# A change to a kernel

A Trainium2 kernel in raw Bass. Each change is traced through the code before it is run; then its result is given, and at the end why.

## The inputs

From the reference program:

~~~python
D_MODEL = 1024
BATCH = 1
SEQ = 512
DEPTH = 2
CHUNK = 64
QBLOCK = 128
EPS = 1e-6
ADA_STD = 0.2
D_FF = 4 * D_MODEL
MIX_A = D_MODEL // 2
POOL_WINDOWS = (2, 4, 8, 16)
POOL_GROUPS = len(POOL_WINDOWS)
POOL_CH = MIX_A // POOL_GROUPS
MIX_B = D_MODEL - MIX_A
SSM_GROUP = 16
SSM_GROUPS = MIX_B // SSM_GROUP
SSM_STATE = 64
DT_MIN = 1e-3
DT_MAX = 1e-1
HEAD_DIM = 64
C_HEADS = (D_MODEL // 2) // HEAD_DIM
D_HEADS = (D_MODEL // 2) // HEAD_DIM
C_W = C_HEADS * HEAD_DIM
D_W = D_HEADS * HEAD_DIM
IDX_HEADS = 8
IDX_DIM = 64
IDX_SCALE = (IDX_HEADS ** -0.5) * (IDX_DIM ** -0.5)
TOPK_MAX = 256
IN_CD_WIDTHS = (C_W, C_W, C_W, IDX_HEADS * IDX_DIM, IDX_DIM, IDX_HEADS, D_W, D_W, D_W)
IN_CD = sum(IN_CD_WIDTHS)
N_EVEN = (DEPTH + 1) // 2
N_ODD = DEPTH // 2
kernel_name = "hybrid_pool_s5_dsa_stickbreak_trunk"
_drawn_inputs = setup_inputs
def setup_inputs(seed: int = 0) -> dict:
    key = jax.random.key(seed)
    ks = jax.random.split(key, 26)
    f32 = jnp.float32
    nrm = lambda k, shape, s: jax.random.normal(k, shape, f32) * s
    D = D_MODEL
    G, P, C = SSM_GROUPS, SSM_STATE, SSM_GROUP
    return {
        "x": nrm(ks[0], (BATCH, SEQ, D), 1.0),
        "c": nrm(ks[1], (BATCH, D), 1.0),
        "norm_g": 1.0 + nrm(ks[2], (DEPTH, 2, D), 0.1),
        "ada_w": nrm(ks[3], (DEPTH, 2, D, 3 * D), ADA_STD * D ** -0.5),
        "ada_b": nrm(ks[4], (DEPTH, 2, 3 * D), 0.01),
        "mlp_w1": nrm(ks[5], (DEPTH, D, D_FF), D ** -0.5),
        "mlp_w2": nrm(ks[6], (DEPTH, D_FF, D), D_FF ** -0.5),
        "ab_w_in": nrm(ks[7], (N_EVEN, D, MIX_A + MIX_B), D ** -0.5),
        "ab_w_out": nrm(ks[8], (N_EVEN, MIX_A + MIX_B, D), (MIX_A + MIX_B) ** -0.5),
        "pool_w": nrm(ks[9], (N_EVEN, POOL_GROUPS, POOL_CH, POOL_CH), POOL_CH ** -0.5),
        "pool_scale": 1.0 + nrm(ks[10], (N_EVEN, MIX_A), 0.1),
        "ssm_lam_re": -0.5 + nrm(ks[11], (N_EVEN, G, P), 0.01),
        "ssm_lam_im": jnp.pi * jnp.arange(P, dtype=f32) + nrm(ks[12], (N_EVEN, G, P), 0.01),
        "ssm_log_dt": jax.random.uniform(ks[13], (N_EVEN, G), f32, math.log(DT_MIN), math.log(DT_MAX)),
        "ssm_b_re": nrm(ks[14], (N_EVEN, G, P, C), (2 * C) ** -0.5),
        "ssm_b_im": nrm(ks[15], (N_EVEN, G, P, C), (2 * C) ** -0.5),
        "ssm_c_re": nrm(ks[16], (N_EVEN, G, C, P), (2 * P) ** -0.5),
        "ssm_c_im": nrm(ks[17], (N_EVEN, G, C, P), (2 * P) ** -0.5),
        "ssm_d": nrm(ks[18], (N_EVEN, MIX_B), 1.0),
        "glu_w": nrm(ks[19], (N_EVEN, MIX_B, MIX_B), MIX_B ** -0.5),
        "glu_b": nrm(ks[20], (N_EVEN, MIX_B), 0.01),
        "cd_w_in": nrm(ks[21], (N_ODD, D, IN_CD), D ** -0.5),
        "cd_w_out": nrm(ks[22], (N_ODD, C_W + D_W, D), (C_W + D_W) ** -0.5),
        "final_g": 1.0 + nrm(ks[23], (D,), 0.1),
    }
def setup_inputs(seed=0):
    import zlib
    import numpy as np
    out = dict(_drawn_inputs(seed))
    spreads = {}
    factors = {'ssm_lam_re': 64.0,
     'ssm_b_re': 3.076,
     'ssm_b_im': 3.373,
     'ssm_c_re': 3.248,
     'ssm_c_im': 3.056,
     'glu_b': 25.979}
    for name, (base, spread) in spreads.items():
        noise = np.random.default_rng([zlib.crc32(name.encode()), seed]).standard_normal(out[name].shape)
        drawn = base * np.exp(spread * noise) if base else spread * noise
        out[name] = __import__('jax').numpy.asarray(drawn.astype(out[name].dtype))
    for name, factor in factors.items():
        out[name] = (out[name] * factor).astype(out[name].dtype)
    return out
~~~

## The kernel

This version passes the check below. Parts that the changes do not touch are left out, as marked.

~~~python
import math
import concourse.bass as bass
from concourse import mybir
ALU = mybir.AluOpType
ACT = mybir.ActivationFunctionType
F32 = mybir.dt.float32
F32R = mybir.dt.float32r
I32 = mybir.dt.int32
AX_X = mybir.AxisListType.X
P = 128
D = 1024
L = 512
KC = D // P
NB = L // P
FF = 4 * D
SQ = KC - 1
SLOT = 256
QUARTERS = 4
QT = FF // QUARTERS // P
EPS = 1e-6
CHUNK = 64
HALF = D // 2
G, S, C = 32, 64, 16
RUN = P // C
NRUN = L // RUN
GT = G // 2
WINDOWS = (2, 4, 8, 16)
PAD = 16
H, HD = 8, 64
TOPK = 128
IDX_SCALE = (8 ** -0.5) * (64 ** -0.5)
SLOPES = [2.0 ** (-8.0 * (h + 1) / H) for h in range(H)]
UNSEEN = -1.0e30
TAKEN = -3.0e38
FAR = 1.0e30
ADA_Q = 3 * D // 4
ADA_RING = 3
ADA_FIRST = 10
def trunk(nc, x, c, norm_g, ada_w, ada_b, mlp_w1, mlp_w2, ab_w_in, ab_w_out, pool_w, pool_scale,
          ssm_lam_re, ssm_lam_im, ssm_log_dt, ssm_b_re, ssm_b_im, ssm_c_re, ssm_c_im, ssm_d,
          glu_w, glu_b, cd_w_in, cd_w_out, final_g, out):
    cursor = [(nc.sbuf_base + 63) // 64 * 64]
    def place(name, shape, dt=F32, offset=None):
        size = 4 * math.prod(shape[1:])
        if offset is None:
            offset = cursor[0]
            cursor[0] += (size + 31) // 32 * 32
        return nc.alloc_sbuf_tensor_at(name, shape, dt, offset=offset)
    xT = place("xT", [P, KC, L])
    h_at = cursor[0]
# ... lines 51 to 77 left out
    def lay(at, name, shape, dt=F32):
        t = place(name, shape, dt, offset=at[0])
        at[0] += (4 * math.prod(shape[1:]) + 31) // 32 * 32
        return t
    ada_first = place("ada_first", [P, ADA_FIRST, ADA_Q], F32, offset=w_at)
    at = [h_at]
# ... lines 84 to 92 left out
    at = [arena]
    f_at = arena
# ... lines 95 to 97 left out
    g_re = lay(at, "g_re", [P, GT, RUN + 1, C])
    g_ni = lay(at, "g_ni", [P, GT, RUN + 1, C])
    toep = lay(at, "toep", [P, G, P])
    e_at = at[0]
    e_re = lay(at, "e_re", [P, GT, P])
    e_im = lay(at, "e_im", [P, GT, P])
    u_at = at[0]
    u_run = lay(at, "u_run", [P, G, NRUN])
    rot_c = lay(at, "rot_c", [P, GT, NRUN])
    rot_s = lay(at, "rot_s", [P, GT, NRUN])
    assert at[0] <= nc.sbuf_usable_end, (at[0], nc.sbuf_usable_end)
    at = [f_at]
    ub = lay(at, "ub", [P, 4, RUN, NRUN])
    kr = place("kr", [2 * C, GT, P], F32, offset=at[0])
    ua = lay(at, "ua", [P, 4, L + PAD])
    at = [f_at]
    b_re = lay(at, "b_re", [P, GT, 2, NRUN])
    b_im = place("b_im", [P, GT, 2, NRUN], F32, offset=h_at + 4 * KC * L + 2 * KC * L)
    y_act = place("y_act", [P, 4, L], F32, offset=f_at)
    at = [e_at]
    s_re = lay(at, "s_re", [P, GT, NRUN])
    s_im = lay(at, "s_im", [P, GT, NRUN])
    s_t1 = lay(at, "s_t1", [P, GT, NRUN])
    s_t2 = lay(at, "s_t2", [P, GT, NRUN])
    sq_x = place("sq_x", [P, 4, L], F32, offset=e_at + 8192)
    f_tmp = place("f_tmp", [P, GT, RUN, C], F32, offset=e_at)
    y_run = place("y_run", [P, G, NRUN], F32, offset=e_at)
    at = [e_at]
    yg_hi = lay(at, "yg_hi", [P, 4, L], F32R)
    yg_lo = lay(at, "yg_lo", [P, 4, L], F32R)
    y_t = place("y_t", [P, 4, L], F32, offset=u_at)
    gate_t = place("gate_t", [P, 4, L], F32, offset=u_at)
    cat_f = place("cat_f", [P, 4, L], F32, offset=u_at + 8192)
    at = [u_at]
    pw_re = lay(at, "pw_re", [P, GT, RUN + 1])
    pw_im = lay(at, "pw_im", [P, GT, RUN + 1])
    pw_ni = lay(at, "pw_ni", [P, GT, RUN + 1])
    cb = [lay(at, f"cb{i}", [P, GT, C]) for i in range(2)]
    bb = [lay(at, f"bb{i}", [P, GT, C]) for i in range(2)]
    assert at[0] <= u_at + 8192
    at = [u_at + 8192]
# ... lines 139 to 144 left out
    at = [arena]
# ... lines 146 to 149 left out
    at = [arena]
# ... lines 151 to 162 left out
    at = [idx_at]
# ... lines 164 to 172 left out
    def probs(step, i):
        if step % 2:
            return probs_b[:, p_at[i]:p_at[i] + (i + 1) * P]
        return work[i][:, 0:(i + 1) * P]
    y_out = place("y_out", [P, NB, D], F32, offset=arena)
    psum = nc.alloc_psum_tensor("psum", [P, 8 * L], F32)
    bank = [psum[:, i * L:(i + 1) * L] for i in range(8)]
    u_dram = nc.dram_tensor("u_scratch", (HALF, L), F32, kind="Internal").ap()
    y_dram = nc.dram_tensor("y_scratch", (HALF, L), F32, kind="Internal").ap()
    def sem(name):
        return nc.alloc_semaphore(name)
    def cols(w, c0, n=SLOT):
        return w.rearrange("(k p) n -> p k n", p=P)[:, :, c0:c0 + n]
    slots = []
    AB_IN = len(slots)
    slots += [cols(ab_w_in[0], c0) for c0 in (HALF, HALF + SLOT, 0, SLOT)]
    GLU = len(slots)
    slots += [glu_w[0].rearrange("(k p) n -> p k n", p=P)]
    AB_OUT = len(slots)
    slots += [cols(ab_w_out[0], c0) for c0 in range(0, D, SLOT)]
    MLP = [len(slots)]
    slots += [None] * (8 * QUARTERS)
    CD_IN = len(slots)
    CD = dict(qc=0, kc=512, vc=1024, qi=1536, ki=2048, wi=2112, qd=2120, kd=2632, vd=3144)
# ... lines 197 to 199 left out
        for half in range(1 if name == "ki" else 2):
            cd_slots.append((name, half))
            slots.append(None if name == "ki" else cols(cd_w_in[0], CD[name] + half * SLOT))
    KI = CD_IN + cd_slots.index(("ki", 0))
    CD_OUT = len(slots)
# ... lines 205 to 207 left out
    NSLOT = len(slots)
    INDEX = [(i, h) for i in range(1, NB) for h in range(8)]
    INDEX_GROUP = 4
    index_first = CD_IN + cd_slots.index(("qd", 0))
    def index_group(n, r):
        at_ = 2 * (n - index_first) + r
        if at_ < 0:
            return range(0)
        return range(min(at_ * INDEX_GROUP, len(INDEX)), min((at_ + 1) * INDEX_GROUP, len(INDEX)))
# ... lines 217 to 226 left out
    first_tile, drains = [], []
# ... lines 228 to 238 left out
    tile_done = sem("tile_done")
# ... lines 240 to 287 left out
    u_out = sem("u_out")
# ... lines 289 to 292 left out
    x_squared = sem("x_squared")
    sq_ready = sem("sq_ready")
    u_in = sem("u_in")
    ua_pad = sem("ua_pad")
    pooled = sem("pooled")
    pool_ps = sem("pool_ps")
    inj_ps = sem("inj_ps")
    inj_read = sem("inj_read")
    states = sem("states")
    y_ps = sem("y_ps")
    y_copied = sem("y_copied")
    y_out_s = [sem(f"y_out{i}") for i in range(2)]
    y_in = [sem(f"y_in{i}") for i in range(2)]
    gelu_hi = sem("gelu_hi")
    gelu_lo = sem("gelu_lo")
    cat_mid = sem("cat_mid")
    cat_hi = sem("cat_hi")
    cat_ready = sem("cat_ready")
    l1_consts = sem("l1_consts")
    wi_ps = sem("wi_ps")
    wi_ready = sem("wi_ready")
    idx_ps = sem("idx_ps")
    idx_rel = sem("idx_rel")
    idx_acc = sem("idx_acc")
    dsel_ready = sem("dsel_ready")
# ... lines 318 to 339 left out
    out_done = sem("out_done")
    def w1_src(layer, q, i):
        return mlp_w1[layer].rearrange("(k p) n -> p k n", p=P)[
            :, :, bass.ds(q * (FF // QUARTERS) + i * SLOT, SLOT)]
    def w2_src(layer, q, i):
        v = mlp_w2[layer].rearrange("(k p) n -> p k n", p=P)
        return v[:, bass.ds(q * QT, QT), i * SLOT:(i + 1) * SLOT]
    ADA_STEPS = 8 * 4
    ADA_EARLY = 8 * 3
    ADA_PE = 8
    def ada_src(a, qt, k):
        return ada_w[a // 2, a % 2, k * P:(k + 1) * P, bass.ds(qt * ADA_Q, ADA_Q)]
    block = nc.Block()
    block.__enter__()
    @block.sync
    def _(sp):
        def rows(v):
            return v.rearrange("(r c) -> r c", c=P)
        sp.dma_start(raw_b[16:32, :], ssm_lam_re[0].rearrange("(t g) p -> t (g p)", g=2)).then_inc(small_in, 16)
        sp.dma_start(raw_b[32:48, :], ssm_lam_im[0].rearrange("(t g) p -> t (g p)", g=2)).then_inc(small_in, 16)
        sp.dma_start(raw_b[0:8, :], rows(final_g)).then_inc(small_in, 16)
        sp.dma_start(raw_b[8:12, :], rows(pool_scale[0])).then_inc(small_in, 16)
        sp.dma_start(raw_b[12:16, :], rows(glu_b[0])).then_inc(small_in, 16)
        def load(n, src, q=None):
            if n >= 2:
                sp.wait_ge(lo_ready, n - 1 + (0 if q is None else 8 * q))
            dst = raw[n % 2][:, :, :]
            if n == GLU:
                dst = dst.rearrange("p a b -> p (a b)").rearrange("p (k n) -> p k n", k=4)
            sp.dma_start(dst, src).then_inc(raw_in[n % 2], 16)
# ... lines 370 to 382 left out
        ada_next = [0]
        def more_ada(count):
            for _ in range(count):
                load_ada(ada_next[0])
                ada_next[0] += 1
# ... lines 388 to 396 left out
        for m in range(RUN):
            for g2 in range(2):
                sp.dma_start(
                    toep[m * C:(m + 1) * C, :, :].rearrange("c (t g) n -> c g t n", g=2)[
                        :, g2, :, (RUN - 1 - m) * C:],
                    kr[g2 * C:(g2 + 1) * C, :, 0:(m + 1) * C]).then_inc(toep_in, 16)
        load(3, slots[3])
        more_ada(ADA_RING)
# ... lines 405 to 416 left out
        def quarter(layer, q):
            n0 = MLP[layer]
            for i in range(8):
                load(n0 + i, w1_src(layer, q, i) if i < 4 else w2_src(layer, q, i - 4), q)
                if layer == 0:
                    for e in (2 * i, 2 * i + 1):
                        sp.wait_ge(ada_used, 2 * ADA_STEPS - ADA_PE - 16 + e + 1 + 16 * q)
                        sp.dma_start(ada_l1_ring[:, e, :], ada_src(2 + e // 8, q, e % 8))\
                          .then_inc(ada_l1[i], 16)
# ... lines 426 to 443 left out
    def _(pool):
        def own(ins):
            pool_n[0] += 1
            ins.then_inc(pool_own, 1)
        def settle():
            pool.wait_ge(pool_own, pool_n[0])
# ... lines 450 to 456 left out
        pool.tensor_copy(recip[:, :], small[:, 0:PAD].bitcast(I32)).then_inc(consts, 1)
        pool.memset(toep[:, :, :], 0.0).then_inc(toep_zero, 1)
        squares = [0]
        def square_tile(k, wait):
            wait()
            if squares[0]:
                pool.wait_ge(sumsq_ready, squares[0])
            if k == 0:
                ins = pool.tensor_tensor(sumsq[:, :], xT[:, k, :], xT[:, k, :], ALU.mult)
            else:
                own(pool.tensor_tensor(work[3][:, 0:L], xT[:, k, :], xT[:, k, :], ALU.mult))
                settle()
                ins = pool.tensor_tensor(sumsq[:, :], sumsq[:, :], work[3][:, 0:L], ALU.add)
            ins.then_inc(sumsq_ready, 1)
            squares[0] += 1
        pool.wait_ge(powers, 1)
        pool.wait_ge(c_ready, 1)
        def bc(c_t):
            return c_t[:, :, :].unsqueeze(2).to_broadcast([P, GT, RUN + 1, C])
        def bp(p_t):
            return p_t[:, :, :].unsqueeze(3).to_broadcast([P, GT, RUN + 1, C])
        def tt(o, a, b, op):
            own(pool.tensor_tensor(o, a, b, op))
            settle()
# ... lines 481 to 488 left out
        def normalise():
            norms[0] += 1
            pool.wait_ge(rstd_ready, norms[0])
            for k in range(KC):
                if k >= 2:
                    pool.wait_ge(h_ready, 8 * (norms[0] - 1) + k - 1)
                pool.tensor_tensor(work[k % 2][:, 0:L], xT[:, k, :], rstd[:, :], ALU.mult)\
                    .then_inc(xn_ready, 1)
# ... lines 497 to 501 left out
        for ct in range(4):
            pool.wait_ge(act_drain, drains[first_tile[AB_IN + 2] + ct][1])
            if ct:
                pool.wait_ge(pooled, ct)
            u = ua[:, ct, :]
            src, step = u, 1
            for r in range(ct + 1):
                settle()
                dst = work[r % 2][:, :]
                own(pool.tensor_tensor(dst[:, PAD:], src[:, PAD:], src[:, PAD - step:PAD + L - step],
                                       ALU.add))
                src, step = dst, 2 * step
            win = WINDOWS[ct]
            settle()
            own(pool.tensor_tensor(src[:, PAD:PAD + win], src[:, PAD:PAD + win], recip[:, 0:win],
                                   ALU.mult))
            own(pool.tensor_scalar(src[:, PAD + win:], src[:, PAD + win:], 1.0 / win, None, ALU.mult))
            settle()
            pool.tensor_tensor(u[:, PAD:], src[:, PAD:], u[:, PAD:], ALU.subtract).then_inc(pooled, 1)
        for k in range(SQ):
            d = drains[first_tile[AB_OUT] + k]
            square_tile(k, lambda: pool.wait_ge(dve_drain, d[1]))
        normalise()
        def quarter(layer, q):
            t0 = first_tile[MLP[layer]]
            base_sq, base_own = squares[0], pool_n[0]
            for i in range(8):
                if i >= 4:
                    for r in range(2):
                        k = (i - 4) * 2 + r
                        if k == SQ:
                            continue
# ... lines 534 to 537 left out
                        else:
# ... lines 539 to 541 left out
                            ins = pool.tensor_tensor(sumsq[:, :], sumsq[:, :], work[3][:, 0:L], ALU.add)
                        ins.then_inc(sumsq_ready, 1)
        def mlp(layer):
            with pool.Fori(0, QUARTERS) as q:
                quarter(layer, q)
            squares[0] += SQ * QUARTERS
            pool_n[0] += (SQ - 1) * QUARTERS
        mlp(0)
        pool.wait_ge(tile_done, first_tile[CD_IN])
        own(pool.memset(tri[:, :], 1.0))
        own(pool.iota(dist[:, :].bitcast(I32), pattern=[[-1, L]], base=L - P, channel_multiplier=1))
        settle()
        own(pool.affine_select(out=tri[:, :], in_=tri[:, :], compare_op=ALU.is_ge, fill=0.0,
                               base=0, pattern=[[-1, P]], channel_multiplier=1))
# ... lines 556 to 558 left out
        def keep_causal(buf, j, signal):
            v = buf[:, z_at[j]:z_at[j] + P]
            ins = pool.affine_select(out=v, in_=v, compare_op=ALU.is_gt, fill=0.0, base=0,
                                     pattern=[[1, P]], channel_multiplier=-1)
            ins.then_inc(signal, 1)
        for step in range(H + 1):
            if step >= 1:
# ... lines 566 to 578 left out
    def _(act):
        def own(ins):
            act_n[0] += 1
            ins.then_inc(act_own, 1)
        def settle():
            act.wait_ge(act_own, act_n[0])
        def rows(v):
            return v.rearrange("(r c) -> r c", c=P)
# ... lines 587 to 599 left out
        def prep(n, q=None):
            m, over = n, 0
            if q is not None:
                over = q
            act.wait_ge(raw_in[n % 2], landed[n] + 64 * over)
            if n >= 2:
                act.wait_ge(tile_done, first_tile[n - 1] + 16 * over)
            w = 2 * HD + 8 if n == KI else SLOT
            act.activation(w_hi[n % 2][:, :, 0:w], raw[n % 2][:, :, 0:w], ACT.Copy).then_inc(hi_ready, 1)
# ... lines 609 to 622 left out
        def norm_rstd(last_tile=None):
            norms[0] += 1
            if last_tile is not None:
                act.wait_ge(dve_drain, drains[last_tile][1])
                act.activation(work[2][:, 0:L], xT[:, KC - 1, :], ACT.Square).then_inc(last_square, 1)
            act.wait_ge(norm_sum, norms[0])
            own(act.activation(rstd[:, :], bank[6], ACT.Ln, scale=1.0 / D, bias=eps_t[:, 0:1]))
            settle()
            act.activation(rstd[:, :], rstd[:, :], ACT.Exp, scale=-0.5).then_inc(rstd_ready, 1)
        def modulate(a):
            act.wait_ge(mods_ready, a + 1)
            for k in range(KC):
                act.wait_ge(xn_ready, 8 * a + k + 1)
                act.activation(h_hi[:, k, :], work[k % 2][:, 0:L], ACT.Identity,
                               scale=mods[:, a, 8 + k:9 + k], bias=mods[:, a, k:k + 1]).then_inc(hh_ready, 1)
        norm_rstd()
        for i in range(8):
            act.wait_ge(mats_ps, i + 1)
            dst = (e_re, e_im)[i // 4][:, (i % 4) * 4:(i % 4) * 4 + 4, :]
            act.activation(dst.rearrange("p t n -> p (t n)"), bank[4 + i % 2], ACT.Copy).then_inc(mats_out, 1)
        for i in range(8, 12):
            act.wait_ge(mats_ps, i + 1)
            t = (i - 8) * 4
            act.activation(kr[:, t:t + 4, :].rearrange("p t n -> p (t n)"), bank[4 + i % 2][0:2 * C, :],
                           ACT.Copy).then_inc(mats_out, 1)
        act.wait_ge(ada_used_pe, ADA_PE)
        act.wait_ge(ada_used, ADA_EARLY - ADA_PE)
        prep(0)
        modulate(0)
        def copy_tile(t, dst, src=None, **kw):
            act.wait_ge(tile_done, t + 1)
            act.activation(dst, bank[t % 4] if src is None else src, ACT.Copy, **kw).then_inc(act_drain, 1)
        def u_by_runs():
            act.wait_ge(u_out, 16 * 4)
            act.wait_ge(kr_ready, 1)
            for m in range(RUN):
                j = RUN - 1 - m
                act.dma_start(u_run[m * C:(m + 1) * C, :, :],
                              u_dram.rearrange("(g c) t -> c g t", c=C)[:, :, j * NRUN:(j + 1) * NRUN])\
                   .then_inc(u_in, 16)
        for n in range(AB_IN, GLU):
# ... lines 664 to 666 left out
            for r in range(2):
                t = first_tile[n] + r
                if n < AB_IN + 2:
                    ct = 2 * (n - AB_IN) + r
                    copy_tile(t, ub[:, ct, :, :], bank[t % 4].rearrange("p (k j) -> p j k", j=RUN))
                    act.wait_ge(act_drain, drains[t][1])
                    act.dma_start(u_dram[ct * P:(ct + 1) * P, :],
                                  ub[:, ct, :, :].rearrange("p j k -> p (j k)")).then_inc(u_out, 16)
                else:
                    act.wait_ge(toep_in, 16 * 2 * RUN)
                    copy_tile(t, ua[:, 2 * (n - AB_IN - 2) + r, PAD:])
        prep(AB_OUT)
        for half in range(2):
            for b in (2 * half, 2 * half + 1):
                act.wait_ge(y_ps, b + 1)
                act.activation(y_run[:, b * 8:b * 8 + 8, :].rearrange("p g k -> p (g k)"), bank[b],
                               ACT.Copy).then_inc(y_copied, 1)
            act.wait_ge(y_copied, 2 * half + 2)
            g0 = half * G // 2
            for i in range(RUN):
                act.dma_start(
                    y_dram.rearrange("(g c) t -> c g t", c=C)[:, g0:g0 + G // 2, i * NRUN:(i + 1) * NRUN],
                    y_run[i * C:(i + 1) * C, g0:g0 + G // 2, :]).then_inc(y_out_s[half], 16)
        for ct in range(4):
            if ct % 2 == 0:
                act.wait_ge(y_out_s[ct // 2], 16 * RUN)
            act.dma_start(y_t[:, ct, :], y_dram[ct * P:(ct + 1) * P, :]).then_inc(y_in[ct // 2], 16)
        for ct in range(4):
            act.wait_ge(y_in[ct // 2], 16 * 2)
            own(act.activation(y_act[:, ct, :], y_t[:, ct, :], ACT.Gelu_apprx_tanh))
            settle()
            act.activation(yg_hi[:, ct, :], y_act[:, ct, :], ACT.Copy).then_inc(gelu_hi, 1)
        for g in range(4):
            act.wait_ge(pool_ps, g + 1)
            act.activation(h_hi[:, g, :], bank[4 + g], ACT.Identity, scale=pb[:, 16 + g:17 + g])\
               .then_inc(cat_hi, 1)
        for m in range(4):
            t = first_tile[GLU] + m
            act.wait_ge(tile_done, t + 1)
            act.activation(gate_t[:, m, :], bank[t % 4], ACT.Sigmoid, bias=pb[:, 20 + m:21 + m])\
               .then_inc(act_drain, 1)
        for m in range(4):
            act.wait_ge(cat_mid, m + 1)
            act.activation(h_hi[:, 4 + m, :], cat_f[:, m, :], ACT.Copy).then_inc(cat_hi, 1)
        for n in range(AB_OUT, MLP[0]):
            prep(n + 1)
        norm_rstd(first_tile[MLP[0]] - 1)
        modulate(1)
        def quarter(layer, q, last=False):
            n0, t0 = MLP[layer], first_tile[MLP[layer]]
            a0 = 32 * layer
            for i in range(8):
                if not (last and i == 7):
                    prep(n0 + i + 1, q)
                if i < 4:
                    for r in range(2):
                        t = 2 * i + r
                        act.wait_ge(tile_done, t0 + t + 1 + 16 * q)
                        if t >= 2:
                            act.wait_ge(a_ready, a0 + t - 1 + 8 * q)
# ... lines 727 to 735 left out
        def index_relu(group):
            for cnt in group:
                i, h = INDEX[cnt]
                act.wait_ge(idx_ps, cnt + 1)
                if cnt >= 2:
                    act.wait_ge(idx_acc, cnt - 1)
                act.activation(work[cnt % 2][:, 0:(i + 1) * P], bank[4 + cnt % 4][:, 0:(i + 1) * P],
                               ACT.Relu).then_inc(idx_rel, 1)
        for j, (name, half) in enumerate(cd_slots):
# ... lines 745 to 754 left out
            else:
                dst = qi_t if name == "qi" else qk[name]
                for r in range(2):
                    copy_tile(t0 + r, dst[:, 2 * half + r, :], scale=HD ** -0.5 if name in ("qd", "qc") else 1.0)
                    if n == index_first and r == 0:
                        act.wait_ge(wi_ps, 1)
                        act.activation(wi_t[:, :, :].rearrange("p b h -> p (b h)"), bank[7][:, 0:NB * 8],
                                       ACT.Copy).then_inc(wi_ready, 1)
                    index_relu(index_group(n, r))
        def out_hi(pair):
            for tile, b, signal in ((pair, 7, oc_ps), (4 + pair, 6, o_ps)):
                act.wait_ge(signal, 2 * pair + 2)
                act.activation(h_hi[:, tile, :], bank[b], ACT.Copy).then_inc(cat_hi, 1)
# ... lines 768 to 819 left out
    def _(dve):
        def own(ins):
            dve_n[0] += 1
            ins.then_inc(dve_own, 1)
        def settle():
            dve.wait_ge(dve_own, dve_n[0])
        def tt(o, a, b, op):
            own(dve.tensor_tensor(o, a, b, op))
            settle()
        def ts(o, a, s1, s2, op0, op1=ALU.bypass):
            own(dve.tensor_scalar(o, a, s1, s2, op0, op1))
            settle()
        def stt(o, a, s1, b, op0, op1):
            own(dve.scalar_tensor_tensor(out=o, in0=a, scalar=s1, in1=b, op0=op0, op1=op1))
            settle()
# ... lines 835 to 853 left out
        def ada_steps(count):
            for _ in range(count):
                ada_step()
# ... lines 857 to 874 left out
        DT, LRDT, TH, RED, MAG, MAG8, SIN, SINH, COS, AR, AI, DEN, RD, X1, X2, ZR, ZI, K_, CU, SU, \
            RC, RS = (0, 1, 2, 3, 4, 5, 6, 7, 8, 9, 10, 11, 12, 13, 14, 15, 16, 17, 18, 19, 20, 21)
        def v(i):
            return sm[:, i, :]
        lr, li = pb[:, 24:40], pb[:, 40:56]
        M, A, SB = ALU.mult, ALU.add, ALU.subtract
# ... lines 881 to 940 left out
        def ada_collect_early():
            n = 6 * ADA_EARLY // 8
            dve.wait_ge(ada_sum, ADA_EARLY // 8)
            dve.tensor_tensor(mods[:, 0, 0:n], bank[7][:, 0:n], pa[:, 32:32 + n], A)\
               .then_inc(mods_part, ADA_EARLY // 8)
        def ada_collect(u):
            a, qt = u // 4, u % 4
            dve.wait_ge(ada_sum, u + 1)
            dve.tensor_tensor(mods[:, a, qt * 6:qt * 6 + 6], bank[7][:, 0:6],
                              pa[:, 32 + a * 24 + qt * 6:32 + a * 24 + qt * 6 + 6], A)\
               .then_inc(mods_part, 1)
        def ada_scale(a, parts):
            dve.wait_ge(mods_part, parts)
            dve.scalar_tensor_tensor(out=mods[:, a, 8:16], in0=mods[:, a, 8:16], scalar=1.0,
                                     in1=pa[:, a * 8:a * 8 + 8], op0=A, op1=M).then_inc(mods_ready, 1)
            dve.wait_ge(mods_ready, a + 1)
        def ada_gate(a, parts):
            dve.wait_ge(mods_part, parts)
            own(dve.tensor_scalar(mods[:, a, 16:24], mods[:, a, 16:24], 1.0, None, A))
            settle()
# ... lines 961 to 976 left out
        def fb(b):
            return b[:, :, :].unsqueeze(2).to_broadcast([P, GT, RUN, C])
        def fp(p):
            return p[:, :, 0:RUN].unsqueeze(3).to_broadcast([P, GT, RUN, C])
# ... lines 981 to 992 left out
        def prep(n, q=None):
            dve.wait_ge(hi_ready, n + 1 + (0 if q is None else 8 * q))
            w = 2 * HD + 8 if n == KI else SLOT
            dve.tensor_tensor(w_lo[n % 2][:, :, 0:w], raw[n % 2][:, :, 0:w],
                              w_hi[n % 2][:, :, 0:w].bitcast(F32), SB).then_inc(lo_ready, 1)
        prep(0)
        def modulate(a):
            for k in range(KC):
                dve.wait_ge(xn_ready, 8 * a + k + 1)
                own(dve.tensor_scalar(work[2 + k % 2][:, 0:L], work[k % 2][:, 0:L],
                                      mods[:, a, 8 + k:9 + k], mods[:, a, k:k + 1], M, A))
                settle()
                dve.wait_ge(hh_ready, 8 * a + k + 1)
                dve.tensor_tensor(h_lo[:, k, :], work[2 + k % 2][:, 0:L], h_hi[:, k, :].bitcast(F32), SB)\
                   .then_inc(h_ready, 1)
# ... lines 1008 to 1019 left out
        def double():
            tt(v(X1), v(CU), v(CU), M)
            tt(v(X2), v(SU), v(SU), M)
            tt(v(SU), v(CU), v(SU), M)
            ts(v(SU), v(SU), 2.0, None, M)
            tt(v(CU), v(X1), v(X2), SB)
# ... lines 1026 to 1028 left out
        keep = small
# ... lines 1030 to 1045 left out
            tt(rot_s[:, :, m:2 * m], x1, x2, A)
            if 2 * m < NRUN:
                double()
            m *= 2
            if m == 4:
                prep(2)
        prep(3)
        dve.wait_ge(toep_in, 16 * 2 * RUN)
        own(dve.memset(ua[:, :, 0:PAD], 0.0))
        settle()
        dve.sem_inc(ua_pad, 1)
        ada_steps(8)
        def flat(t):
            return t[:, :, :].rearrange("p t k -> p (t k)")
        xr, xi = psum[:, 4 * L:6 * L], psum[:, 6 * L:8 * L]
        dve.wait_ge(u_out, 64)
        own(dve.memset(b_re[:, :, :, :], 0.0))
        dve.wait_ge(inj_ps, 1)
        tt(flat(s_re), xr, flat(rot_c), M)
        tt(flat(s_t1), xi, flat(rot_s), M)
        tt(flat(s_im), xi, flat(rot_c), M)
        tt(flat(s_t2), xr, flat(rot_s), M)
        dve.sem_inc(inj_read, 1)
        tt(flat(s_re), flat(s_re), flat(s_t1), A)
        tt(flat(s_im), flat(s_im), flat(s_t2), SB)
        for s_ in (s_re, s_im):
            for t in range(GT):
                own(dve.tensor_tensor_scan(s_[:, t, :], keep[:, 16 + t:17 + t].to_broadcast([P, NRUN]),
                                           s_[:, t, :], 0.0, M, A))
        settle()
        dve.wait_ge(tile_done, first_tile[GLU])
        own(dve.memset(b_im[:, :, :, :], 0.0))
        def to_blocks(b, op, last=False):
            for g2 in range(2):
                part = slice(S * g2, S * g2 + S)
                ins = dve.tensor_tensor(b[part, :, g2, 1:], s_t1[part, :, 0:NRUN - 1],
                                        s_t2[part, :, 0:NRUN - 1], op)
                if last and g2 == 1:
                    ins.then_inc(states, 1)
                else:
                    own(ins)
            if not last:
                settle()
        tt(flat(s_t1), flat(s_re), flat(rot_c), M)
        tt(flat(s_t2), flat(s_im), flat(rot_s), M)
        to_blocks(b_re, SB)
        tt(flat(s_t1), flat(s_re), flat(rot_s), M)
        tt(flat(s_t2), flat(s_im), flat(rot_c), M)
        to_blocks(b_im, A, last=True)
        ada_collect(3)
        ada_gate(0, 4)
        ada_steps(8)
        prep(GLU)
        ada_steps(4)
        ada_collect(4)
        ada_steps(2)
        for ct in range(4):
            dve.wait_ge(gelu_hi, ct + 1)
            dve.tensor_tensor(yg_lo[:, ct, :], y_act[:, ct, :], yg_hi[:, ct, :].bitcast(F32), SB)\
               .then_inc(gelu_lo, 1)
        for g in range(4):
            dve.wait_ge(cat_hi, g + 1)
            dve.scalar_tensor_tensor(out=h_lo[:, g, :], in0=bank[4 + g], scalar=pb[:, 16 + g:17 + g],
                                     in1=h_hi[:, g, :].bitcast(F32), op0=M, op1=SB).then_inc(cat_ready, 1)
        prep(AB_OUT)
        ada_steps(6)
        for m in range(4):
            dve.wait_ge(act_drain, drains[first_tile[GLU] + m][1])
            dve.tensor_tensor(cat_f[:, m, :].rearrange("p (k j) -> p j k", j=RUN),
                              gate_t[:, m, :].rearrange("p (j k) -> p j k", j=RUN),
# ... lines 1116 to 1121 left out
        def residual(t, k, a, q=None):
            over = 0 if q is None else q
            dve.wait_ge(tile_done, t + 1 + 16 * over)
            dve.scalar_tensor_tensor(out=xT[:, k, :], in0=bank[t % 4], scalar=mods[:, a, 16 + k:17 + k],
                                     in1=xT[:, k, :], op0=M, op1=A).then_inc(dve_drain, 1)
# ... lines 1127 to 1140 left out
        modulate(1)
        def quarter(layer, q, last=False):
            n0, t0 = MLP[layer], first_tile[MLP[layer]]
            a0 = 32 * layer
            for i in range(8):
                if not (last and i == 7):
                    prep(n0 + i + 1, q)
                if layer == 0:
                    for r in range(2):
# ... lines 1150 to 1155 left out
                        else:
                            dve.wait_ge(ada_used, 2 * ADA_STEPS - ADA_PE + e + 16 * q)
                            ins = dve.scalar_tensor_tensor(out=ada_acc[:, :], in0=src,
                                                           scalar=pb[:, k:k + 1], in1=ada_acc[:, :],
                                                           op0=M, op1=A)
                        ins.then_inc(ada_used, 1)
                for r in range(2):
                    t = 2 * i + r
# ... lines 1164 to 1189 left out
        def block_score(i):
            return score[:, sc_at[i]:sc_at[i] + (i + 1) * P]
# ... lines 1192 to 1210 left out
        def take_round(i):
            own(dve.max(out=top8, in_=block_score(i)))
            settle()
            own(dve.match_replace(out=block_score(i), in_to_replace=top8, in_values=block_score(i),
                                  imm_value=TAKEN))
            settle()
# ... lines 1217 to 1230 left out
        for j, (name, half) in enumerate(cd_slots):
# ... lines 1232 to 1241 left out
        def out_lo(pair):
            for r, (tile, b) in enumerate(((pair, 7), (4 + pair, 6))):
                dve.wait_ge(cat_hi, 8 + 2 * pair + r + 1)
                dve.tensor_tensor(h_lo[:, tile, :], bank[b], h_hi[:, tile, :].bitcast(F32), SB)\
                   .then_inc(cat_ready, 1)
        def softplus_sum(head):
            dve.wait_ge(z_soft, head + 1)
            dve.scalar_tensor_tensor(out=sp_sb[head % 2][:, :], in0=z_sb[head % 2][:, :], scalar=0.0,
                                     in1=sp_sb[head % 2][:, :], op0=ALU.max, op1=A).then_inc(sp_diag, 1)
# ... lines 1251 to 1305 left out
    def _(pe):
        def mm(o, lhsT, rhs, start, stop, **kw):
            return nc.tensor.matmul(o, lhsT, rhs, start=start, stop=stop, **kw)
        def transpose(o, in_):
            n = in_.shape[0]
            return nc.tensor.transpose(o, in_, ident[0:n, 0:n])
        def product(o, w, x_, first, last):
            (w_h, w_l), (x_h, x_l) = w, x_
            mm(o, w_h, x_h, first, False)
            mm(o, w_h, x_l, False, False)
            return mm(o, w_l, x_h, False, last)
# ... lines 1317 to 1330 left out
        def x_squares(k):
            if k == 0:
                pe.wait_ge(c_ready, 1)
            pe.wait_ge(x_squared, k + 1)
            mm(bank[6], ones[:, :], sq_x[:, k % 4, :], k == 0, k == KC - 1)\
                .then_inc(norm_sum if k == KC - 1 else norm_part, 1)
        def ada_early(e):
            pe.wait_ge(ada_in0[e % ADA_FIRST], 16 * (e // ADA_FIRST + 1))
            for j in range(6):
                o = bank[7][:, e // 8 * 6 + j:e // 8 * 6 + j + 1]
                last = mm(o, ada_first[:, e % ADA_FIRST, j * P:(j + 1) * P], pb[:, e % 8:e % 8 + 1],
                          e == 0 and j == 0, e == ADA_PE - 1 and j == 5, skip_group_check=True)
            last.then_inc(ada_used_pe, 1)
            if e == ADA_PE - 1:
                pe.wait_ge(ada_used_pe, ADA_PE)
                pe.sem_inc(ada_sum, 1)
# ... lines 1347 to 1358 left out
        def ada_sums(value, unit, q=None):
            early = unit < ADA_EARLY // 8
            if not early:
                pe.wait_ge(mods_part, unit)
            pe.wait_ge(ada_used, value - ADA_PE)
            acc = ada_acc_b if q is None and unit in (2, 5) else ada_acc
            c0 = 6 * unit if early else 0
            for j in range(6):
                last = mm(bank[7][:, c0 + j:c0 + j + 1], acc[:, j * P:(j + 1) * P], ones[:, 0:1], True, True)
            last.then_inc(ada_sum, 1)
        norms = [1]
        def norm(value):
            pe.wait_ge(sumsq_ready, value)
            pe.wait_ge(rstd_ready, norms[0])
            mm(bank[6], ones[:, :], sumsq[:, :], True, False)
            pe.wait_ge(last_square, norms[0])
            mm(bank[6], ones[:, :], work[2][:, 0:L], False, True).then_inc(norm_sum, 1)
            norms[0] += 1
        for e in range(4, ADA_PE):
# ... lines 1378 to 1401 left out
        def slot_ready(n, q=None):
            pe.wait_ge(lo_ready, n + 1 + (0 if q is None else 8 * q))
        def tile_free(t, q=None):
            if t >= 4:
                by_dve, count = drains[t - 4]
                pe.wait_ge(dve_drain if by_dve else act_drain, count + (0 if q is None else 8 * q))
        def weight(n, k, c0, w=P):
            return w_hi[n % 2][:, k, c0:c0 + w], w_lo[n % 2][:, k, c0:c0 + w]
        def h(k, c0=0, w=L):
            return h_hi[:, k, c0:c0 + w], h_lo[:, k, c0:c0 + w]
        def tile(n, t, r, q=None, moving=h):
            tile_free(t, q)
            for k in range(8):
                last = product(bank[t % 4], weight(n, k, r * P), moving(k), k == 0, k == 7)
            last.then_inc(tile_done, 1)
        def first_tiles(n, t, ready, value, q=None, moving=h):
            for r in range(2):
                tile_free(t + r, q)
            for k in range(8):
                pe.wait_ge(ready, value(k))
                for r in range(2):
                    last = product(bank[(t + r) % 4], weight(n, k, r * P), moving(k), k == 0, k == 7)
                    if k == 7:
                        last.then_inc(tile_done, 1)
        def plain_slots(n0, count, ready, base):
            for n in range(n0, n0 + count):
                slot_ready(n)
                if n == n0:
                    first_tiles(n, first_tile[n], ready, lambda k: base + k + 1)
                else:
                    for r in range(2):
                        tile(n, first_tile[n] + r, r)
        def injections():
            pe.wait_ge(u_in, 16 * RUN)
            pe.wait_ge(mods_part, 3)
            for g in range(G):
                t, p0 = g // 2, S * (g % 2)
                for e_, b0 in ((e_re, 4), (e_im, 6)):
                    o = bank[b0 + t // 8][p0:p0 + S, (t % 8) * NRUN:(t % 8 + 1) * NRUN]
                    last = mm(o, e_[:, t, p0:p0 + S], u_run[:, g, :], True, True)
            last.then_inc(inj_ps, 1)
        plain_slots(AB_IN, 3, h_ready, 0)
        injections()
        plain_slots(AB_IN + 3, 1, h_ready, 0)
        pe.wait_ge(toep_in, 16 * 2 * RUN)
        pe.wait_ge(act_drain, drains[first_tile[GLU] - 1][1])
        def y_at(g, count=1):
            return bank[g // 8][:, (g % 8) * NRUN:(g % 8 + count) * NRUN]
        for g in range(G):
            mm(y_at(g), toep[:, g, :], u_run[:, g, :], g % 8 == 0, False, skip_group_check=True)
        pe.wait_ge(inj_read, 1)
        ada_sums(8 * 4, 3)
        pe.wait_ge(states, 1)
        for t in range(GT):
            for g_, b_ in ((g_re, b_re), (g_ni, b_im)):
                last = mm(y_at(2 * t, 2), g_[:, t, 1:, :].rearrange("p m c -> p (m c)"),
                          b_[:, t, :, :].rearrange("p g k -> p (g k)"),
                          False, g_ is g_ni and t % 4 == 3, skip_group_check=True)
            if t % 4 == 3:
                last.then_inc(y_ps, 1)
        ada_sums(8 * 5, 4)
        pe.wait_ge(poolw_in, 16)
        for g in range(4):
            pe.wait_ge(pooled, g + 1)
            if g == 3:
                pe.wait_ge(mods_part, 5)
            mm(bank[4 + g], pool_w_t[:, g, :], ua[:, g, PAD:], True, True).then_inc(pool_ps, 1)
        slot_ready(GLU)
        pe.wait_ge(y_copied, 4)
        glu_h = w_hi[GLU % 2][:, :, :].rearrange("p a b -> p (a b)").rearrange("p (k n) -> p k n", k=4)
        glu_l = w_lo[GLU % 2][:, :, :].rearrange("p a b -> p (a b)").rearrange("p (k n) -> p k n", k=4)
        t = first_tile[GLU]
        for m in range(4):
            tile_free(t + m)
        for k in range(4):
            pe.wait_ge(gelu_lo, k + 1)
            for m in range(4):
# ... lines 1479 to 1481 left out
                if k == 3:
                    last.then_inc(tile_done, 1)
        pe.wait_ge(cat_ready, 4)
        ada_sums(8 * 6, 5)
# ... lines 1486 to 1496 left out
        def a(k):
            return a_hi[:, k, :], a_lo[:, k, :]
# ... lines 1499 to 1516 left out
        def index_products(group):
            for cnt in group:
                i, hh = INDEX[cnt]
                if cnt == 3:
                    pe.wait_ge(wi_ready, 1)
                if cnt >= 4:
                    pe.wait_ge(idx_rel, cnt - 3)
                p0 = HD * (hh % 2)
                mm(bank[4 + cnt % 4][:, 0:(i + 1) * P], qi_t[p0:p0 + HD, hh // 2, i * P:(i + 1) * P],
                   ki_t[p0:p0 + HD, 0:(i + 1) * P], True, True).then_inc(idx_ps, 1)
        for j, (name, half) in enumerate(cd_slots):
            n = CD_IN + j
# ... lines 1529 to 1555 left out
        def dsa_cat(pair):
            return 8 + 2 * pair + 1
        def stick_cat(pair):
            return 8 + 2 * pair + 2
# ... lines 1560 to 1629 left out
INPUTS = ["x", "c", "norm_g", "ada_w", "ada_b", "mlp_w1", "mlp_w2", "ab_w_in", "ab_w_out", "pool_w",
          "pool_scale", "ssm_lam_re", "ssm_lam_im", "ssm_log_dt", "ssm_b_re", "ssm_b_im", "ssm_c_re",
          "ssm_c_im", "ssm_d", "glu_w", "glu_b", "cd_w_in", "cd_w_out", "final_g"]
def kernel(**inputs):
# ... lines 1634 to 1638 left out
    for name in INPUTS:
        a = np.ascontiguousarray(inputs[name])
        arrays[f"in_{name}"] = a
        args.append(nc.dram_tensor(f"in_{name}", a.shape, mybir.dt.from_np(a.dtype),
                                   kind="ExternalInput").ap())
    out = nc.dram_tensor("out", (1, L, D), F32, kind="ExternalOutput")
# ... lines 1645 to 1648 left out
~~~

## The check

Each version is built for the chip and then run in the instruction-level simulator with its race detector on. The run must end, and the outputs must be finite and agree with the reference within bounds. A version can fail by a data race, a semaphore race, a deadlock, NaN or inf, wrong values, a read of memory that it has not written, or a refusal by the build. The simulator fills memory that was never written with NaN and refuses most reads of bytes that still belong to an earlier tile. The race detector takes semaphore waits and drains, with what follows from them, as order. Queue order serves between TensorE's matmuls and transposes, except in the row-tile case below; on another engine it does not order a compute instruction's write after an earlier compute instruction's read, whatever the distance. It also counts as data races, when nothing orders them, two engines on one PSUM bank and 32-partition quadrant, reads included; two matmuls from different row tiles of one tiling mode into one bank and quadrant; and two Pool instructions in which different Q7 cores both read or both write the same 16 partitions, the cores being counted from each operand's start partition. A wait on an engine's compute instruction covers its earlier compute instructions. Most reads of SBUF or PSUM bytes last written under another tensor's name are refused, padding included.

## Change 1, to the kernel above

~~~diff
--- before.py
+++ after.py
@@ -111,8 +111,7 @@
     kr = place("kr", [2 * C, GT, P], F32, offset=at[0])
     ua = lay(at, "ua", [P, 4, L + PAD])
     at = [f_at]
-    b_re = lay(at, "b_re", [P, GT, 2, NRUN])
-    b_im = place("b_im", [P, GT, 2, NRUN], F32, offset=h_at + 4 * KC * L + 2 * KC * L)
+    y_run = place("y_run", [P, G, NRUN], F32, offset=f_at)
     y_act = place("y_act", [P, 4, L], F32, offset=f_at)
     at = [e_at]
     s_re = lay(at, "s_re", [P, GT, NRUN])
@@ -121,7 +120,6 @@
     s_t2 = lay(at, "s_t2", [P, GT, NRUN])
     sq_x = place("sq_x", [P, 4, L], F32, offset=e_at + 8192)
     f_tmp = place("f_tmp", [P, GT, RUN, C], F32, offset=e_at)
-    y_run = place("y_run", [P, G, NRUN], F32, offset=e_at)
     at = [e_at]
     yg_hi = lay(at, "yg_hi", [P, 4, L], F32R)
     yg_lo = lay(at, "yg_lo", [P, 4, L], F32R)
@@ -302,6 +300,7 @@
     y_ps = sem("y_ps")
     y_copied = sem("y_copied")
     y_out_s = [sem(f"y_out{i}") for i in range(2)]
+    y_out_pool = [sem(f"y_out_pool{i}") for i in range(2)]
     y_in = [sem(f"y_in{i}") for i in range(2)]
     gelu_hi = sem("gelu_hi")
     gelu_lo = sem("gelu_lo")
@@ -349,6 +348,9 @@
     ADA_PE = 8
     def ada_src(a, qt, k):
         return ada_w[a // 2, a % 2, k * P:(k + 1) * P, bass.ds(qt * ADA_Q, ADA_Q)]
+    def y_rows(half, i):
+        return y_dram.rearrange("(g c) t -> c g t", c=C)[
+            :, half * GT:(half + 1) * GT, i * NRUN:(i + 1) * NRUN]
     block = nc.Block()
     block.__enter__()
     @block.sync
@@ -518,6 +520,15 @@
             own(pool.tensor_scalar(src[:, PAD + win:], src[:, PAD + win:], 1.0 / win, None, ALU.mult))
             settle()
             pool.tensor_tensor(u[:, PAD:], src[:, PAD:], u[:, PAD:], ALU.subtract).then_inc(pooled, 1)
+        for half in range(2):
+            pool.wait_ge(y_copied, 2 * half + 2)
+            for i in range(1, RUN, 2):
+                pool.dma_start(y_rows(half, i), y_run[i * C:(i + 1) * C, half * GT:(half + 1) * GT, :])\
+                    .then_inc(y_out_pool[half], 16)
+            pool.wait_ge(y_out_s[half], 16 * RUN // 2)
+            pool.wait_ge(y_out_pool[half], 16 * RUN // 2)
+            for ct in (2 * half, 2 * half + 1):
+                pool.dma_start(y_t[:, ct, :], y_dram[ct * P:(ct + 1) * P, :]).then_inc(y_in[half], 16)
         for k in range(SQ):
             d = drains[first_tile[AB_OUT] + k]
             square_tile(k, lambda: pool.wait_ge(dve_drain, d[1]))
@@ -679,18 +690,14 @@
         for half in range(2):
             for b in (2 * half, 2 * half + 1):
                 act.wait_ge(y_ps, b + 1)
-                act.activation(y_run[:, b * 8:b * 8 + 8, :].rearrange("p g k -> p (g k)"), bank[b],
-                               ACT.Copy).then_inc(y_copied, 1)
+                act.activation(y_run[:, half * GT + b % 2:(half + 1) * GT:2, :],
+                               bank[b].rearrange("p (g k) -> p g k", k=NRUN), ACT.Copy).then_inc(y_copied, 1)
             act.wait_ge(y_copied, 2 * half + 2)
-            g0 = half * G // 2
-            for i in range(RUN):
-                act.dma_start(
-                    y_dram.rearrange("(g c) t -> c g t", c=C)[:, g0:g0 + G // 2, i * NRUN:(i + 1) * NRUN],
-                    y_run[i * C:(i + 1) * C, g0:g0 + G // 2, :]).then_inc(y_out_s[half], 16)
-        for ct in range(4):
-            if ct % 2 == 0:
-                act.wait_ge(y_out_s[ct // 2], 16 * RUN)
-            act.dma_start(y_t[:, ct, :], y_dram[ct * P:(ct + 1) * P, :]).then_inc(y_in[ct // 2], 16)
+            for i in range(0, RUN, 2):
+                act.dma_start(y_rows(half, i), y_run[i * C:(i + 1) * C, half * GT:(half + 1) * GT, :])\
+                   .then_inc(y_out_s[half], 16)
+        act.preload_act_table(ACT.Gelu_apprx_tanh)
+        act.wait_ge(states, 2)
         for ct in range(4):
             act.wait_ge(y_in[ct // 2], 16 * 2)
             own(act.activation(y_act[:, ct, :], y_t[:, ct, :], ACT.Gelu_apprx_tanh))
@@ -1055,43 +1062,31 @@
         settle()
         dve.sem_inc(ua_pad, 1)
         ada_steps(8)
-        def flat(t):
-            return t[:, :, :].rearrange("p t k -> p (t k)")
-        xr, xi = psum[:, 4 * L:6 * L], psum[:, 6 * L:8 * L]
-        dve.wait_ge(u_out, 64)
-        own(dve.memset(b_re[:, :, :, :], 0.0))
+        def chain(half):
+            def flat(t):
+                return t[:, half * GT // 2:(half + 1) * GT // 2, :].rearrange("p t k -> p (t k)")
+            xr, xi = bank[4 + half], bank[6 + half]
+            tt(flat(s_re), xr, flat(rot_c), M)
+            tt(flat(s_t1), xi, flat(rot_s), M)
+            tt(flat(s_im), xi, flat(rot_c), M)
+            tt(flat(s_t2), xr, flat(rot_s), M)
+            dve.sem_inc(inj_read, 1)
+            tt(flat(s_re), flat(s_re), flat(s_t1), A)
+            tt(flat(s_im), flat(s_im), flat(s_t2), SB)
+            for s_ in (s_re, s_im):
+                for t in range(half * GT // 2, (half + 1) * GT // 2):
+                    own(dve.tensor_tensor_scan(s_[:, t, :], keep[:, 16 + t:17 + t].to_broadcast([P, NRUN]),
+                                               s_[:, t, :], 0.0, M, A))
+            settle()
+            own(dve.tensor_tensor(flat(s_t1), flat(s_re), flat(rot_c), M))
+            tt(flat(s_t2), flat(s_im), flat(rot_s), M)
+            tt(flat(s_t1), flat(s_t1), flat(s_t2), SB)
+            own(dve.tensor_tensor(flat(s_re), flat(s_re), flat(rot_s), M))
+            tt(flat(s_im), flat(s_im), flat(rot_c), M)
+            dve.tensor_tensor(flat(s_t2), flat(s_re), flat(s_im), A).then_inc(states, 1)
         dve.wait_ge(inj_ps, 1)
-        tt(flat(s_re), xr, flat(rot_c), M)
-        tt(flat(s_t1), xi, flat(rot_s), M)
-        tt(flat(s_im), xi, flat(rot_c), M)
-        tt(flat(s_t2), xr, flat(rot_s), M)
-        dve.sem_inc(inj_read, 1)
-        tt(flat(s_re), flat(s_re), flat(s_t1), A)
-        tt(flat(s_im), flat(s_im), flat(s_t2), SB)
-        for s_ in (s_re, s_im):
-            for t in range(GT):
-                own(dve.tensor_tensor_scan(s_[:, t, :], keep[:, 16 + t:17 + t].to_broadcast([P, NRUN]),
-                                           s_[:, t, :], 0.0, M, A))
-        settle()
-        dve.wait_ge(tile_done, first_tile[GLU])
-        own(dve.memset(b_im[:, :, :, :], 0.0))
-        def to_blocks(b, op, last=False):
-            for g2 in range(2):
-                part = slice(S * g2, S * g2 + S)
-                ins = dve.tensor_tensor(b[part, :, g2, 1:], s_t1[part, :, 0:NRUN - 1],
-                                        s_t2[part, :, 0:NRUN - 1], op)
-                if last and g2 == 1:
-                    ins.then_inc(states, 1)
-                else:
-                    own(ins)
-            if not last:
-                settle()
-        tt(flat(s_t1), flat(s_re), flat(rot_c), M)
-        tt(flat(s_t2), flat(s_im), flat(rot_s), M)
-        to_blocks(b_re, SB)
-        tt(flat(s_t1), flat(s_re), flat(rot_s), M)
-        tt(flat(s_t2), flat(s_im), flat(rot_c), M)
-        to_blocks(b_im, A, last=True)
+        for half in range(2):
+            chain(half)
         ada_collect(3)
         ada_gate(0, 4)
         ada_steps(8)
@@ -1445,20 +1440,26 @@
         plain_slots(AB_IN + 3, 1, h_ready, 0)
         pe.wait_ge(toep_in, 16 * 2 * RUN)
         pe.wait_ge(act_drain, drains[first_tile[GLU] - 1][1])
-        def y_at(g, count=1):
-            return bank[g // 8][:, (g % 8) * NRUN:(g % 8 + count) * NRUN]
+        def y_at(g):
+            t = g // 2
+            return bank[2 * (t // 8) + g % 2][:, (t % 8) * NRUN:(t % 8 + 1) * NRUN]
         for g in range(G):
-            mm(y_at(g), toep[:, g, :], u_run[:, g, :], g % 8 == 0, False, skip_group_check=True)
-        pe.wait_ge(inj_read, 1)
-        ada_sums(8 * 4, 3)
-        pe.wait_ge(states, 1)
-        for t in range(GT):
-            for g_, b_ in ((g_re, b_re), (g_ni, b_im)):
-                last = mm(y_at(2 * t, 2), g_[:, t, 1:, :].rearrange("p m c -> p (m c)"),
-                          b_[:, t, :, :].rearrange("p g k -> p (g k)"),
-                          False, g_ is g_ni and t % 4 == 3, skip_group_check=True)
-            if t % 4 == 3:
-                last.then_inc(y_ps, 1)
+            mm(y_at(g), toep[:, g, :], u_run[:, g, :], g % GT < 2, False, skip_group_check=True)
+        def state_outputs(t, g2):
+            part = slice(S * g2, S * g2 + S)
+            for g_, b_ in ((g_re, s_t1), (g_ni, s_t2)):
+                last_ = mm(y_at(2 * t + g2)[:, 1:], g_[part, t, 1:, :].rearrange("p m c -> p (m c)"),
+                           b_[part, t, 0:NRUN - 1], False, t % 8 == 7 and g_ is g_ni, skip_group_check=True)
+            if t % 8 == 7:
+                last_.then_inc(y_ps, 1)
+        for half in range(2):
+            pe.wait_ge(states, half + 1)
+            for t in range(half * GT // 2, (half + 1) * GT // 2):
+                for g2 in range(2):
+                    state_outputs(t, g2)
+            if half == 0:
+                pe.wait_ge(inj_read, 2)
+                ada_sums(8 * 4, 3)
         ada_sums(8 * 5, 4)
         pe.wait_ge(poolw_in, 16)
         for g in range(4):
~~~

### Trace

1. The hunks, in order.
- Placement: `b_re`, `b_im` go; `y_run` moves from `e_at` to `f_at`, over `ub`, `kr`/`ua` start and `y_act`.
- New semaphores `y_out_pool[0..1]`; helper `y_rows(half, i)`.
- Pool: stores odd `i` of `y_run`, waits on both store semaphores, loads `y_t`.
- ACT: strided copies of banks 0-3 into `y_run`, even `i` stores, `preload_act_table`, `wait_ge(states, 2)`.
- DVE: `chain(half)` reads banks 4+half and 6+half, results in `s_t1`, `s_t2`; `inj_read` and `states` reach 2.
- PE: new `y_at`; state matmuls with K=64 at partition 0 or 64; `ada_sums(8 * 4, 3)` after half 0.

2. Extent at `f_at`. `ub` is 4·8·64·4 = 8192 bytes; `y_run` is 32·64·4 = 8192; `y_act` is 4·512·4 = 8192. `ua` and `kr` begin at `f_at` + 8192, untouched. The F matrices also lie at `f_at` (lines 95-97, left out) and precede `ub`.

3. Is `y_run` written while `ub` is still being stored? The removed `dve.wait_ge(u_out, 64)` guarded `b_re`. New chain: `u_by_runs` has `act.wait_ge(u_out, 16 * 4)` before the `u_in` DMAs; `injections` waits `u_in` ≥ 128; PE later raises `y_ps`; ACT waits `y_ps` ≥ b+1. That wait orders the write after the `ub` reads. The removed `tile_done` wait guarded only `b_im`, which no longer exists.

4. Is `y_act` written while `y_run` is still read? Gelu ct=0 writes bytes 0-2047 of `f_at`, ct=1 bytes 2048-4095: groups 0-15 at 256 bytes each, half 0. It waits `y_in[0]` ≥ 32; those loads follow Pool's waits `y_out_s[0]` ≥ 64 and `y_out_pool[0]` ≥ 64, so all eight half-0 stores have finished. ct=2,3 cover groups 16-31 and wait `y_in[1]` likewise. `16 * RUN // 2` = 128 // 2 = 64 = four DMAs × 16 on each semaphore; every wait is for the full total, so no partial count can meet it.

5. `yg_hi` (`e_at`, 8192 bytes) overlays `s_re`, `s_im`; `yg_lo` overlays `s_t1`, `s_t2`. `yg_hi` follows `act.wait_ge(states, 2)`, raised by the last DVE reader of `s_re`, `s_im`. `yg_lo` waits `gelu_hi`; ACT has by then waited `y_ps` ≥ 4. PE's `y_ps` increments sit on t=7 g2=0, t=7 g2=1, t=15 g2=0, t=15 g2=1; the fourth is the last reader of `s_t2`, and covers the earlier ones.

6. `y_t` overlays `u_run` (`u_at`). Pool's first load follows `y_copied` ≥ 2, hence `y_ps` ≥ 2, issued after all 32 `toep` matmuls that read `u_run`. Covered. `rot_c` starts at `u_at` + 8192, outside `y_t`.

7. DVE neighbours inside `chain`. `own(s_t1 = s_re·rot_c)` then `tt(s_t2 ...)` settles both. `own(s_re = s_re·rot_s)` follows settled readers; `tt(s_im ...)` settles; the last op writes `s_t2`, whose reader was settled. Halves use disjoint t ranges 0-7 and 8-15; `flat` gives 8·64 = 512 columns, equal to one bank. `injections` writes `bank[b0 + t // 8]`, matching `bank[4 + half]`, `bank[6 + half]`. Values: `s_t1` = re·c − im·s, `s_t2` = re·s + im·c, as the old `b_re`, `b_im`. PE reads half 0 while DVE writes half 1: other columns.

8. Banks 4-7. `ada_sums(8 * 4, 3)` writes bank 7 after `inj_read` ≥ 2, raised after the settled reads of banks 5 and 7. The pool matmuls into banks 4-7 come later in PE's stream, behind that same wait. Deadlock? `ada_sums(32, 3)` needs `ada_used` ≥ 24, supplied by `ada_steps(8)` before the chains. `ada_sums(8 * 5, 4)` needs `ada_collect(3)` and further steps, none waiting on y. Pool waits `y_copied` after all four `pooled` increments, and `y_copied` does not depend on later Pool work. No cycle.

9. Start flags. g=0 → bank 0, g=1 → bank 1, g=16 → bank 2, g=17 → bank 3; `g % GT < 2` is true exactly for these. The Trainium skill, "PSUM — Partial Sum Buffer", says the first start clears the bank's bits and later matmuls overwrite where clear, add where set. Each `toep` matmul overwrites its 64 columns, the state matmuls add on columns 1-63 from state k−1. Column 0 keeps the `toep` term, as the zero column of `b_re` gave.

10. Layout. Bank 2·half + g2, slot t%8 holds g = 2t + g2. ACT writes `y_run[:, half*16 + b%2 : (half+1)*16 : 2]`: b=1 gives 1,3,…,15; b=2 gives 16,…,30. Correct. Does ACT read a bank PE still writes? b=0 is read after `y_ps` 1 (last bank-0 matmul) while PE writes bank 1, then bank 7; b=2 at `y_ps` 3 while PE writes bank 3. Always another bank.

11. Row tiles. State matmuls contract over 64 partitions: g2=0 is the row tile at 0, g2=1 the tile at 64. Operands share the start partition; output is 128 partitions × 63 columns, stationary 8·16 = 128 contiguous columns. Tile 0 writes banks 0 and 2 only, tile 64 banks 1 and 3 only, so no two row tiles of this mode share a bank. The `toep` matmuls are full-row, another mode; the check's rule names tiles of one mode. Banks 0-3 are next written by GLU after `pe.wait_ge(y_copied, 4)`. Do reads across row tiles conflict? Both only read SBUF, on disjoint partitions.

12. Pool's DMAs. Plain fp32 copies, SBUF partitions on dim 0 (16·i onward, 16 partitions), legal from GpSimd. `y_out_pool` is new and used by Pool's queue alone; `y_in` is now raised only by Pool; `y_out_s` only by ACT. DRAM: stores of half h cover rows 256h to 256h+255, all eight column blocks between the two queues; loads ct = 2h, 2h+1 read these rows after both waits. The stores read `y_run` after `y_copied` ≥ 2h+2, all bytes written under that name. The Q7-core rule concerns Pool datapath instructions; the neighbours (`pooled` subtract on `ua`, `square_tile`) touch other bytes, and `square_tile` waits `dve_drain`.

13. `act.preload_act_table` touches no tensor; whether the builder accepts it is not settled by the printed lines, and the Trainium skill does not say. Space shrinks.

14. Weighing. No certain fault was found. The riskiest new access is the alternating row-tile accumulation, kept apart by `bank[2 * (t // 8) + g % 2]`; next is `y_act` over `y_run`, closed by `act.wait_ge(y_in[ct // 2], 16 * 2)` behind Pool's two store waits. Remaining doubt lies in the builder call of step 13 and the K=128 to K=64 mode change within one bank. The version is expected to pass.

Verdict before the run: it passes the check (chance of passing: 77 in 100).

### Result

The version passed the check. It also gave the right result on a Trainium2 chip.

## Why change 1 passed

A near version failed with a data race:

~~~text
PsumBankConflict: PSUM bank conflict (core 0): PE WRITE(psum) and the earlier PE WRITE(psum) both use PSUM bank 0, partitions 0-31, and nothing orders them: the earlier instruction is PE instruction #466 and engine PE is only synchronized with PE instructions through #432. PSUM collision: two Tensor Engine matmuls from different row tiles (stationary operands at SBUF partitions 0 and 64, tiling mode 64x128) write the same PSUM bank quadrant (partitions 0-127 and 0-127) without ordering. The PE array runs different row tiles of one tiling mode concurrently; on trn2 this is NRT error 1004 (PSUM_COLLISION) at 4 or more fp32 columns per matmul and silently wrong sums at 1-2 columns.
[cut]
~~~

From that version to this one (the hunks that bear on the fault; 2 others are left out):

~~~diff
--- before.py
+++ after.py
@@ -689,6 +691,6 @@
             for b in (2 * half, 2 * half + 1):
                 act.wait_ge(y_ps, b + 1)
-                act.activation(y_run[:, b * 8:b * 8 + 8, :].rearrange("p g k -> p (g k)"), bank[b],
-                               ACT.Copy).then_inc(y_copied, 1)
+                act.activation(y_run[:, half * GT + b % 2:(half + 1) * GT:2, :],
+                               bank[b].rearrange("p (g k) -> p g k", k=NRUN), ACT.Copy).then_inc(y_copied, 1)
             act.wait_ge(y_copied, 2 * half + 2)
             for i in range(0, RUN, 2):
@@ -1439,23 +1441,21 @@
         pe.wait_ge(toep_in, 16 * 2 * RUN)
         pe.wait_ge(act_drain, drains[first_tile[GLU] - 1][1])
-        def y_at(g, count=1):
-            return bank[g // 8][:, (g % 8) * NRUN:(g % 8 + count) * NRUN]
+        def y_at(g):
+            t = g // 2
+            return bank[2 * (t // 8) + g % 2][:, (t % 8) * NRUN:(t % 8 + 1) * NRUN]
         for g in range(G):
-            mm(y_at(g), toep[:, g, :], u_run[:, g, :], g % 8 == 0, False, skip_group_check=True)
-        def state_outputs(t, g2, last_of_bank):
+            mm(y_at(g), toep[:, g, :], u_run[:, g, :], g % GT < 2, False, skip_group_check=True)
+        def state_outputs(t, g2):
             part = slice(S * g2, S * g2 + S)
             for g_, b_ in ((g_re, s_t1), (g_ni, s_t2)):
-                last_ = mm(bank[t // 4][:, (t % 4 * 2 + g2) * NRUN + 1:(t % 4 * 2 + g2 + 1) * NRUN],
-                           g_[part, t, 1:, :].rearrange("p m c -> p (m c)"), b_[part, t, 0:NRUN - 1],
-                           False, last_of_bank and g_ is g_ni, skip_group_check=True)
-            return last_
+                last_ = mm(y_at(2 * t + g2)[:, 1:], g_[part, t, 1:, :].rearrange("p m c -> p (m c)"),
+                           b_[part, t, 0:NRUN - 1], False, t % 8 == 7 and g_ is g_ni, skip_group_check=True)
+            if t % 8 == 7:
+                last_.then_inc(y_ps, 1)
         for half in range(2):
             pe.wait_ge(states, half + 1)
-            for j in range(4):
-                t = half * GT // 2 + j
-                for t_, g2 in ((t, 0), (t + 4, 1), (t, 1), (t + 4, 0)):
-                    last = state_outputs(t_, g2, j == 3 and (t_, g2) in ((t, 1), (t + 4, 0)))
-                    if j == 3 and (t_, g2) in ((t, 1), (t + 4, 0)):
-                        last.then_inc(y_ps, 1)
+            for t in range(half * GT // 2, (half + 1) * GT // 2):
+                for g2 in range(2):
+                    state_outputs(t, g2)
             if half == 0:
                 pe.wait_ge(inj_read, 2)
~~~

The change cuts the state matmuls to 64 contraction rows: `part = slice(S * g2, S * g2 + S)` puts g2=0 on the row tile at partition 0 and g2=1 on the row tile at 64. The kernel before the change contracted over all 128 partitions of the zero-padded `b_re` and `b_im`, so no row tiles existed there.

The deciding rule stands in the message and in the Trainium skill, "PSUM — Partial Sum Buffer": different row tiles of one tiling mode must not write one bank and quadrant without ordering. Queue order does not serve.

The line `bank[2 * (t // 8) + g % 2]` keeps them apart. Tile 0 writes banks 0 and 2, tile 64 banks 1 and 3. `g % GT < 2` starts these banks at g = 0, 1, 16, 17, and the strided copy `y_run[:, half * GT + b % 2:(half + 1) * GT:2, :]` restores group order.

The near version wrote `bank[t // 4]` for both g2. Its order `(t, 0), (t + 4, 1), (t, 1), (t + 4, 0)` only spaced them out, with no wait between. The message reports bank 0 with stationary operands at partitions 0 and 64, likely (0, 0) against (0, 1).

The trace in hindsight. Step 11 decided it: the two row tiles share no bank.

Step 1 is false in "over `ub`, `kr`/`ua` start": `y_run` fills 8192 bytes, exactly `ub`, and `kr` and `ua` begin behind it, as step 2 then states. Step 13 is false in "Space shrinks": `b_re` and `b_im` were overlays at fixed offsets that never moved `cursor`, so the extent is unchanged.

Left-out lines carried step 2 (the F matrices, a guess), step 3 (the call of `u_by_runs`) and step 8 (`ada_step`, the count 24).

The result settles both doubts: the build accepts `preload_act_table`, and the change from 128 to 64 rows within one bank passed the check and gave right values in the chip run.

To carry over. When a change cuts matmuls to operand slices starting at different partitions (row tiles at 0 and 64), work out the PSUM bank of each tile's output for every loop index, and check that no bank and quadrant is written by two row tiles of one mode without a wait or an explicit drain that orders them. Interleaving them in the queue gives no order.
